# A change to a kernel

A Trainium2 kernel in raw Bass. Each change is traced through the code before it is run; then its result is given, and at the end why.

## The inputs

From the reference program:

~~~python
D_MODEL = 1024
BATCH = 1
SEQ = 128
DEPTH = 1
DEC_BATCH = 1
DEC_SEQ = 512
PAST_LEN = 128
GRID_W = 64
HEAD_DIM = 64
A_HEADS = 8
A_KV_HEADS = 2
A_WINDOW = 128
A_BLOCK = 128
B_HEADS = 8
NA_ROWS = 8
NA_COLS = 16
D_FF = -(-8 * D_MODEL // (3 * 256)) * 256
ROPE_BASE = 10000.0
RMS_EPS = 1e-6
NEG = -1e30
A_Q = A_HEADS * HEAD_DIM
A_KV = A_KV_HEADS * HEAD_DIM
B_W = B_HEADS * HEAD_DIM
D_IN = A_Q + 2 * A_KV + 3 * B_W + 2 * D_MODEL
SPLITS = [A_Q, A_Q + A_KV, A_Q + 2 * A_KV, A_Q + 2 * A_KV + B_W,
          A_Q + 2 * A_KV + 2 * B_W, A_Q + 2 * A_KV + 3 * B_W,
          A_Q + 2 * A_KV + 3 * B_W + D_MODEL]
kernel_name = "hybrid_dit_window_natten_prefix_step"
_drawn_inputs = setup_inputs
def setup_inputs(seed: int = 0) -> dict:
    key = jax.random.key(seed)
    ks = jax.random.split(key, 26)
    f32 = jnp.float32
    nrm = lambda k, s: jax.random.normal(k, s, dtype=f32)
    return {
        "x_prompt": nrm(ks[0], (BATCH, SEQ, D_MODEL)),
        "x_sample": nrm(ks[1], (DEC_BATCH, DEC_SEQ, D_MODEL)),
        "cache_a_k": nrm(ks[2], (DEC_BATCH, DEPTH, PAST_LEN, A_KV_HEADS, HEAD_DIM)),
        "cache_a_v": nrm(ks[3], (DEC_BATCH, DEPTH, PAST_LEN, A_KV_HEADS, HEAD_DIM)),
        "cache_b_k": nrm(ks[4], (DEC_BATCH, DEPTH, PAST_LEN, B_HEADS, HEAD_DIM)),
        "cache_b_v": nrm(ks[5], (DEC_BATCH, DEPTH, PAST_LEN, B_HEADS, HEAD_DIM)),
        "c": nrm(ks[6], (DEC_BATCH, D_MODEL)),
        "c_ctx": nrm(ks[7], (D_MODEL,)),
        "w_ada": nrm(ks[8], (DEPTH, D_MODEL, 6 * D_MODEL)) * (0.5 * D_MODEL ** -0.5),
        "b_ada": nrm(ks[9], (DEPTH, 6 * D_MODEL)) * 0.02,
        "g_attn": 1.0 + 0.05 * nrm(ks[10], (DEPTH, D_MODEL)),
        "w_in": nrm(ks[11], (DEPTH, D_MODEL, D_IN)) * D_MODEL ** -0.5,
        "q_norm_a": 1.0 + 0.05 * nrm(ks[12], (DEPTH, HEAD_DIM)),
        "k_norm_a": 1.0 + 0.05 * nrm(ks[13], (DEPTH, HEAD_DIM)),
        "q_norm_b": 1.0 + 0.05 * nrm(ks[14], (DEPTH, HEAD_DIM)),
        "k_norm_b": 1.0 + 0.05 * nrm(ks[15], (DEPTH, HEAD_DIM)),
        "sink_a": nrm(ks[16], (DEPTH, A_HEADS)),
        "rpb_b": 0.1 * nrm(ks[17], (DEPTH, B_HEADS, 2 * NA_ROWS - 1, 2 * NA_COLS - 1)),
        "w_out_a": nrm(ks[18], (DEPTH, A_Q, D_MODEL)) * A_Q ** -0.5,
        "w_out_b": nrm(ks[19], (DEPTH, B_W, D_MODEL)) * B_W ** -0.5,
        "w_o": nrm(ks[20], (DEPTH, D_MODEL, D_MODEL)) * D_MODEL ** -0.5,
        "g_ffn": 1.0 + 0.05 * nrm(ks[21], (DEPTH, D_MODEL)),
        "w_gate": nrm(ks[22], (DEPTH, D_MODEL, D_FF)) * D_MODEL ** -0.5,
        "w_up": nrm(ks[23], (DEPTH, D_MODEL, D_FF)) * D_MODEL ** -0.5,
        "w_down": nrm(ks[24], (DEPTH, D_FF, D_MODEL)) * D_FF ** -0.5,
    }
def setup_inputs(seed=0):
    import zlib
    import numpy as np
    out = dict(_drawn_inputs(seed))
    spreads = {}
    factors = {'cache_a_k': 7.559,
     'cache_a_v': 6.153,
     'cache_b_k': 5.789,
     'cache_b_v': 4.335,
     'q_norm_a': 8.0,
     'q_norm_b': 8.0,
     'sink_a': 64.0,
     'rpb_b': 8.0,
     'g_ffn': 3.932}
    for name, (base, spread) in spreads.items():
        noise = np.random.default_rng([zlib.crc32(name.encode()), seed]).standard_normal(out[name].shape)
        drawn = base * np.exp(spread * noise) if base else spread * noise
        out[name] = __import__('jax').numpy.asarray(drawn.astype(out[name].dtype))
    for name, factor in factors.items():
        out[name] = (out[name] * factor).astype(out[name].dtype)
    return out
~~~

## The kernel

This version passes the check below. Parts that the changes do not touch are left out, as marked.

~~~python
import numpy as np
import concourse.bass as bass
from concourse import mybir
from contextlib import ExitStack, contextmanager
P = 128
D_MODEL, D_FF = 1024, 2816
CTX, LAT = 128, 512
T = CTX + LAT
TH = T // 2
KT = D_MODEL // P
GRID_W, HD = 64, 64
ROWS = LAT // GRID_W
# ... lines 13 to 20 left out
RING = 4
N_QKV = 18
U_GATE = N_QKV
N_GATE = 8
N_GATE_ATT = 7
U_OUT = U_GATE + N_GATE
U_MERGE = U_OUT + 4
U_WO = U_MERGE + 12
# ... lines 29 to 33 left out
N_SEVEN = KT - SEVEN_N
def split_count(u):
    return u + 1 if u < U_SEVEN else u + 1 - 3 * N_SEVEN
def pe_count(u):
    if u < U_SEVEN:
        return u + 1
    if u < U_WO:
        return U_SEVEN + (u - U_SEVEN) // 3 + 1
    return u + 1 - 2 * N_SEVEN
SHIFT1, SCALE1, GATE1, SHIFT2, SCALE2, GATE2 = range(6)
# ... lines 44 to 51 left out
JOBS = []
# ... lines 53 to 62 left out
    i, half = tile_of(f)
# ... lines 64 to 68 left out
    return sum(f is None for _, f, _ in JOBS[:j])
# ... lines 70 to 82 left out
N_ADA2, ADA2_SLOTS = 4 * KT, 5
ADA2_OF = [0, 0, 0, 1, 2, 1, 1, 1, 1, 0, 0, 2, 2, 0, 1, 2, 2, 0]
ADA2_QKV = sum(ADA2_OF)
ADA2_A = 7
V_BADA, V_GATTN, V_GFFN, V_GAIN, V_SINK, N_VEC = 0, 48, 56, 64, 68, 76
C_IDENT, C_HEADS, C_ONE, C_SEL, C_COS, C_SIN, C_MASK, N_CONST = 0, 128, 130, 131, 133, 645, 1157, 1669
ADA_GRP, ADA_N = 4, 2 * P
QA, KA, QB, KB = 0, 4, 5, 9
N_QK = 13
# ... lines 92 to 97 stand in the diff
TR_QA, TR_KA, TR_QB, TR_KB, N_TR = 0, 5, 7, 12, 17
TURN_QA, TURN_QB, TURN_KB = [1, 2, 7, 3, 0], [5, 4, 6, 5, 4], [0, 1, 2, 0, 1]
ST_QA, ST_KA, ST_QB, ST_KB, N_STAT = 0, 40, 50, 90, 130
class Chain:
    def __init__(self, eng, sem):
        self.eng, self.sem, self.n, self.loop = eng, sem, 0, 0
    def mark(self, ins):
        ins.then_inc(self.sem, 1)
        self.n += 1
# ... lines 107 to 117 left out
def hybrid_dit_program(nc, x_t, c_t, w_ada1, w_ada, w_main, vecs, consts, cache_ka,
# ... lines 119 to 123 left out
    with ctx:
        def sb(name, shape, dt=F32, scope=ctx):
            return scope.enter_context(nc.sbuf_tensor(name, shape, dt))
        def sem(name):
            return ctx.enter_context(nc.semaphore(name))
        vec = sb("vec", [P, N_VEC])
        cst = sb("cst", [P, C_COS])
        mod = sb("mod", [P, 48 * 2])
        gain = sb("gain", [P, 2 * KT * 2])
        small = sb("small", [P, 64])
# ... lines 134 to 140 stand in the diff
        stat_sd = sb("stat_sd", [P, N_STAT])
        stat_r = sb("stat_r", [P, N_STAT])
        stage = sb("stage", [P, RING, 1024])
        w_hi = sb("w_hi", [P, RING, 1024], F32R)
        w_lo = sb("w_lo", [P, RING, 1024], F32R)
        h_hi = sb("h_hi", [P, KT, T], F32R)
        h_lo = sb("h_lo", [P, KT, T], F32R)
        s0 = ExitStack()
        scr = sb("scr", [P, 10 * T], scope=s0)
        def scr_tile(i):
            return scr[:, i * T:(i + 1) * T]
        sq = [scr_tile(i) for i in range(KT)]
        acc = scr_tile(2)
        rbc = scr_tile(3)
# ... lines 155 to 164 stand in the diff
        rope_s, rope_m = scr[:, 0:512], scr[:, 512:1024]
        ada_sb = [scr[:, 5760 + i * ADA_N:5760 + (i + 1) * ADA_N] for i in (0, 1)]
        ta, tb = scr_tile(0), scr_tile(1)
        ft_sb, ft_second = scr_tile(3), scr_tile(4)
        late, kept = scr_tile(4), [scr_tile(6 + i) for i in range(4)]
# ... lines 170 to 183 left out
        with ExitStack() as s1:
            x = sb("x", [P, KT * T], scope=s1)
            qk = sb("qk", [P, N_QK, T], scope=s1)
            va = sb("va", [P, 5, P], scope=s1)
            vb = sb("vb", [P, 4, 512], scope=s1)
            vbz = sb("vbz", [P, 2, 512], scope=s1)
# ... lines 190 to 192 left out
            cvb = sb("cvb", [P, 512], scope=s1)
            cossin = sb("cossin", [P, 2 * LAT], scope=s1)
            cos, sin = cossin[:, 0:LAT], cossin[:, LAT:2 * LAT]
# ... lines 196 to 207 stand in the diff
            junk_late = qk_flat[:, 2048:3072]
            ada1_st = ([qk[:, :, :].rearrange("p a t -> p (a t)")[:, i * 2048:(i + 1) * 2048] for i in range(4)]
                       + [vf[:, :, :].rearrange("p a t -> p (a t)")[:, 0:2048]])
# ... lines 211 to 238 left out
        ps = ctx.enter_context(nc.psum_tensor("ps", [P, 8, 512], F32))
        ident, heads1, one1 = cst[:, C_IDENT:C_IDENT + P], cst[:, C_HEADS:C_HEADS + 2], cst[:, C_ONE:C_ONE + 1]
        sel = cst[:, C_SEL:C_SEL + 2]
        def slot_ps(s):
            return ps[:, 2 * s:2 * s + 2, 0:TH]
        def halves(tile):
            return tile.rearrange("p (a b) -> p a b", a=2)
# ... lines 246 to 256 left out
        pool_set = sem("pool_set")
# ... lines 258 to 261 left out
        ada_dve = sem("ada_dve")
        mod1 = sem("mod1")
# ... lines 264 to 270 stand in the diff
        hi_done, lo_done, pe_unit = sem("hi_done"), sem("lo_done"), sem("pe_unit")
        act_read = sem("act_read")
# ... lines 273 to 275 left out
        cbc_moved = sem("cbc_moved")
# ... lines 277 to 279 left out
        bb_zero = sem("bb_zero")
        score_done, ttr_done, exp_done, norm_done, t_done, pt_done, pv_done, o_done = (
            sem(n) for n in ("score_done", "ttr_done", "exp_done", "norm_done", "t_done", "pt_done", "pv_done", "o_done"))
# ... lines 283 to 290 left out
        left_hi, left_lo, left_used = ({op: sem(f"{kind}_{op}") for op in LEFT} for kind in ("hi", "lo", "used"))
# ... lines 292 to 294 left out
        t_sum, t_hi_done, t_ready = sem("t_sum"), sem("t_hi_done"), sem("t_ready")
        p1_copied, c11_done, v_done, c22_done, c12_done, c21_done = (
# ... lines 297 to 304 stand in the diff
            if mixer == "A":
                k = qk[r, KA, :]
                if blk == 0:
                    return [(384, k[:, 0:CTX])]
                n = blk - 1
                keys = [k[:, CTX + 128 * (n - 1):CTX + 128 * n]] if n else []
# ... lines 311 to 324 left out
        def value_parts(mixer, t, blk, hh):
            lo = columns(mixer, t, blk)[0]
            if mixer == "A":
                c = slice(hh * HD, (hh + 1) * HD)
                if blk == 0:
                    return [(lo, P, va[:, 0, c])]
                n = blk - 1
                tiles = ([va[:, n, c]] if n else []) + [cva[:, c], va[:, n + 1, c]]
                tiles += [va[:, n + 2, c]] if n < 3 else []
                return [(lo + P * i, P, v) for i, v in enumerate(tiles)]
            c = slice(t * P + hh * HD, t * P + (hh + 1) * HD)
            if blk == 0:
                return [(0, P, vb[:, 0, c])]
            ctxp = [(0, P, cvb[:, c])]
            if blk == 1:
                return ctxp + [(192, P, vb[:, 1, c]), (64, P, vbz[:, 0, c])]
# ... lines 341 to 359 stand in the diff
            if p in (0, FIRST_B) or (p < FIRST_B and n >= 2 * ADA2_A) or n >= 2 * (N_ADA2 - ADA2_QKV):
                return None
            return ADA2_QKV + n // 2, n % 2
        ADA2_LATE = ADA2_QKV + ADA2_A
        def ada2_slot(a):
            return a % ADA2_SLOTS if a < ADA2_QKV else 3 + a % 2 if a < ADA2_LATE else ADA2_SLOTS + (a - ADA2_LATE) % 2
        def ada2_unit(a):
            if a >= ADA2_LATE:
                return late_unit[(a - ADA2_LATE) % 2]
# ... lines 369 to 376 stand in the diff
            return 2 + k if k <= 2 else 6 + k % 2
        X_BY_SP, X_BY_ACT = (0, 2, 4, 5, 6, 7), (1, 3)
# ... lines 379 to 434 left out
        def _(sp):
# ... lines 436 to 493 left out
            def load_bias(t, j):
                sp.dma_start(bb[:, j, :, 128:384], rpb[t, j, :, :, :]).then_inc(bias_in[j], 16)
            for p in range(N_PAIRS):
                if p == 2 * ADA2_A:
                    sp.wait_ge(bb_zero, 1)
                    for j in range(4):
                        load_bias(0, j)
                mixer, t, blk = PAIRS[p]
                if mixer == "B" and blk and t < 3:
                    sp.wait_ge(ttr_done, 2 * p + 2)
                    load_bias(t + 1, blk - 1)
                if p == FIRST_B - 2:
                    load_ada2(ADA2_LATE)
# ... lines 507 to 516 stand in the diff
                if u == U_WO + RING:
# ... lines 518 to 539 left out
        @block.gpsimd
# ... lines 541 to 552 stand in the diff
                u, n = JOB_UNIT + 2 * j, job_half(j) * P
                pool.wait_ge(*unit_arrived(u + 1))
                pool.dma_start(left_stage("S1", j), w_main[u + 1, :, n:2 * n], accum_op=ALU.add).then_inc(s1_sum, 16)
# ... lines 556 to 563 left out
            def s2(j):
                pool.wait_ge(*sum_made("S1", j))
# ... lines 566 to 605 left out
        def _(act):
# ... lines 607 to 610 left out
            def h_tile(n, k, norm, cols):
# ... lines 612 to 615 left out
                for kind, part in ((0, slice(0, CTX)), (1, slice(max(cols.start, CTX), cols.stop))):
# ... lines 617 to 620 left out
                    ins = act.activation(h32[:, part], xn[k % 2][:, part], ACT.Identity,
                                         bias=mod[:, s:s + 1], scale=gain[:, g:g + 1])
# ... lines 623 to 748 left out
            for i in (3, 4):
# ... lines 750 to 787 stand in the diff
                    w = P // ROWS
# ... lines 789 to 818 stand in the diff
                act.activation(m_hi[:, n, :], gates[2 * n] if n < 4 else ta, ACT.Copy, scale=0.5).then_inc(mhi_done, 1)
            def gate_t_high(t):
                act.wait_ge(t_sum, t + 1)
                act.activation(gt_high[t], gt_full[t], ACT.Copy).then_inc(t_hi_done, 1)
            def gate_high(op, i):
# ... lines 824 to 826 left out
                act.activation(w_hi[:, slot, w], gate_stage(op, i), ACT.Copy).then_inc(left_hi[op], 1)
# ... lines 828 to 1050 left out
        def _(dve):
# ... lines 1052 to 1097 left out
            def ada2_part(a, v):
                if not v:
                    dve.wait_ge(ada2_in[ada2_slot(a)], ada2_arrived(a))
                ada_sum(a, 2 * KT + a, ada2_unit(a), v)
# ... lines 1102 to 1162 left out
            for u in range(3, N_QKV):
# ... lines 1164 to 1194 left out
                    rope_when(KA, TR_KA + 1)
                for _ in range(ADA2_OF[u]):
# ... lines 1197 to 1263 stand in the diff
                dve.wait_ge(yhi_done, k + 1)
                dve.tensor_tensor(y_lo[:, k, :], x[:, k * T:(k + 1) * T], y_hi[:, k, :].bitcast(F32),
                                  ALU.subtract).then_inc(y_ready, 1)
            split_lo(U_GATE + N_GATE_ATT + RING, (U_GATE + N_GATE_ATT) % RING)
# ... lines 1268 to 1277 stand in the diff
                    ins = dve.scalar_tensor_tensor(out=halves(dst), in0=halves(dst), scalar=1.0, in1=slot_ps(slot),
                                                   op0=ALU.add, op1=ALU.mult)
# ... lines 1280 to 1282 left out
            def merged_low(n):
                ga = gates[2 * n] if n < 4 else ta
                dve.wait_ge(mhi_done, n + 1)
                dve.scalar_tensor_tensor(out=m_lo[:, n, :], in0=ga, scalar=0.5, in1=m_hi[:, n, :].bitcast(F32),
                                         op0=ALU.mult, op1=ALU.subtract).then_inc(m_ready, 1)
# ... lines 1288 to 1337 left out
                dve.tensor_tensor(gate_stage("S1", i), gate_stage("A21", i), gate_stage("A22", i), ALU.add).then_inc(s1_own, 1)
# ... lines 1339 to 1341 left out
                dve.tensor_tensor(gate_stage("S2", i), gate_stage("S3", i), gate_stage("A22", i), ALU.add).then_inc(s2_own, 1)
# ... lines 1343 to 1352 left out
                dve.tensor_tensor(g_c11, gate_product("A12", i), g_p1, ALU.add).then_inc(c11_done, 1)
            def gate_u2_v(i):
                dve.wait_ge(left_used["S2"], i + 1)
                own.mark(dve.tensor_tensor(g_c21, gate_product("S2", i), g_p1, ALU.subtract))
                own.wait()
                dve.tensor_tensor(g_v, gate_product("S1", i), g_c21, ALU.add).then_inc(v_done, 1)
# ... lines 1359 to 1389 left out
            for i in range(N_SEVEN):
                more = i + 1 < N_SEVEN
# ... lines 1392 to 1431 left out
            for j in range(4):
                split_lo(U_WO + j + RING, (U_WO + j) % RING)
                dve.wait_ge(pe_unit, pe_count(U_WO + j))
                add_gated(j, j, GATE1).then_inc(dve_read, 1)
                dve.wait_ge(sq_done, KT + j + 1)
                if j == 1:
                    dve.tensor_tensor(acc, scr_tile(0), scr_tile(1), ALU.add).then_inc(sum2_done, 2)
                elif j > 1:
                    dve.wait_ge(sum2_done, j)
# ... lines 1441 to 1447 stand in the diff
                    dst = x[:, at + t0:at + t1]
                    ins = dve.scalar_tensor_tensor(out=dst, in0=ps[:, 2 * slot + half, t0:t1], scalar=mod[:, g:g + 1],
                                                   in1=dst, op0=ALU.mult, op1=ALU.add)
                ins.then_inc(x1_done, 1)
            def sum_half(half, n):
                i = 4 * half + n - 4
                dve.wait_ge(sq_done, KT + 4 + i + 1)
                dve.wait_ge(sum2_done, 4 + i)
                a = acc[:, half * TH:(half + 1) * TH]
                dve.tensor_tensor(a, a, sq2[i % 4], ALU.add).then_inc(sum2_done, 1)
# ... lines 1458 to 1505 left out
            def y_low(f):
                i, half = tile_of(f)
                end = TH if i < half else T
# ... lines 1509 to 1560 left out
                dve.tensor_tensor(left_stage("S1", j), left_stage("S1", j), left_stage("A22", j), ALU.add).then_inc(s1_own, 1)
# ... lines 1562 to 1564 left out
                dve.tensor_tensor(left_stage("S2", j), left_stage("A11", j), left_stage("S1", j), ALU.add).then_inc(s2_own, 1)
# ... lines 1566 to 1574 left out
                dve.tensor_tensor(by_half[:, H_C11, :], of_product("A12"), by_half[:, H_P1, :], ALU.add).then_inc(c11_done, 1)
            def u2_v_c12(j):
                dve.wait_ge(left_used["S2"], nth(j))
                own.mark(dve.tensor_tensor(by_half[:, H_U, :], of_product("S2"), by_half[:, H_P1, :], ALU.subtract))
                own.wait()
                dve.tensor_tensor(by_half[:, H_V, :], of_product("S1"), by_half[:, H_U, :], ALU.add).then_inc(v_done, 1)
# ... lines 1581 to 1682 left out
        def _(pe):
            def k_products(out, w_slot, wk, r_hi, r_lo, rk, start, stop):
                w = slice(wk * P, (wk + 1) * P)
                for n, (wt, rt) in enumerate(((w_hi, r_hi), (w_hi, r_lo), (w_lo, r_hi))):
                    for half in range(2):
                        ins = pe.matmul(out[:, half, :], wt[:, w_slot, w], rt[:, rk, half * TH:(half + 1) * TH],
                                        start=start and n == 0, stop=stop and n == 2)
                return ins
            def unit(slot, w_slot, r_hi, r_lo, nk=KT, before=None):
                for k in range(nk):
                    if before:
                        before(k)
                    ins = k_products(slot_ps(slot), w_slot, k, r_hi, r_lo, k, k == 0, k == nk - 1)
                return ins
# ... lines 1697 to 1851 left out
                turn_b(B_KB, i)
# ... lines 1853 to 1882 stand in the diff
                for c in range(len(parts[0])):
                    for hh in range(2):
# ... lines 1885 to 1922 stand in the diff
                    t = slice(TH, T) if op == "S4" else slice(0, TH)
                    return (h_hi, h_lo)[part][:, k + (0 if op == "A11" else 4), t]
                return (gt_high, gt_low)[part][("S1", "S2", "S3", "A22").index(op)][:, k, :]
# ... lines 1926 to 1932 stand in the diff
                for op in GATE_ORDER:
                    pe.wait_ge(*free[op])
                    pe.wait_ge(left_lo[op], i + 1)
                    if i == 0 and op not in ("A11", "A12", "S4"):
                        pe.wait_ge(t_ready, ("S1", "S2", "S3", "A22").index(op) + 1)
# ... lines 1938 to 1944 left out
            for n in range(KT):
# ... lines 1946 to 1951 stand in the diff
                    u = U_MERGE + 3 * (n - 4)
                    for m in range(2):
                        pe.wait_ge(lo_done, u + 1)
                        pe.wait_ge(dve_read, 3)
                        unit(2 + m, u % RING, h_hi, h_lo).then_inc(pe_unit, 1)
# ... lines 1957 to 1961 left out
                for k in range(KT):
                    if n < SEVEN_N:
                        if k == 0:
                            pe.wait_ge(lo_done, u + 1)
# ... lines 1966 to 1972 stand in the diff
                            pe.wait_ge(out_lo, 2 * (n - SEVEN_N) + k // 4 + 1)
                        slot, wk = 0, (k + 4) % 8
# ... lines 1975 to 1981 stand in the diff
            for j in (2, 3):
                pe.wait_ge(lo_done, split_count(U_WO + j))
                unit(j, (U_WO + j) % RING, m_hi, m_lo).then_inc(pe_unit, 1)
# ... lines 1985 to 1996 left out
            for half in range(2):
                for j in range(4):
                    if not half:
                        pe.wait_ge(lo_done, split_count(U_WO + 4 + j))
# ... lines 2001 to 2007 stand in the diff
            for half in range(2):
                for j in range(4):
                    if not half:
                        pe.wait_ge(lo_done, split_count(U_FFN + j))
# ... lines 2012 to 2014 left out
                    if half:
                        ins.then_inc(pe_unit, 1)
                    elif j == 1:
                        rms2_stats(1)
            for m in range(2):
                pe.wait_ge(lo_done, split_count(U_FFN + 4 + m))
# ... lines 2021 to 2057 left out
            for j in range(len(JOBS)):
                if j == 0:
                    free = dict(A11=(a32_done, 2), S1=(a32_done, 2), A12=(a32_done, 2), S4=(a32_done, 2),
                                S2=(silu_done, 3), S3=(silu_done, 3), A22=(a32_done, 3))
                else:
                    free = dict(A11=(p1_copied, nth(j - 1)), S1=(v_done, nth(j - 1)), A12=(c11_done, nth(j - 1)), S4=(c12_done, nth(j - 1)),
# ... lines 2064 to 2074 left out
def _main_units(w_in, w_out_a, w_out_b, w_o, w_gate, w_up, w_down):
    head_cols = np.arange(A_HEADS * HD).reshape(2, 4, HD).transpose(1, 0, 2).reshape(-1)
    win = _tiles(w_in)
    def rows(w, per):
# ... lines 2079 to 2097 left out
    half = HD // 4
# ... lines 2099 to 2130 left out
def kernel(x_prompt, x_sample, cache_a_k, cache_a_v, cache_b_k, cache_b_v, c, c_ctx, w_ada, b_ada, g_attn, w_in,
# ... lines 2132 to 2163 left out
    for name, v in arrays.items():
        arrays[name] = v = np.ascontiguousarray(v)
        args.append(nc.dram_tensor(name, v.shape, mybir.dt.from_np(v.dtype), kind="ExternalInput").ap())
    for name, shape in outs.items():
        args.append(nc.dram_tensor(name, shape, mybir.dt.from_np(f), kind="ExternalOutput").ap())
# ... lines 2169 to 2175 left out
~~~

## The check

Each version is built for the chip and then run in the instruction-level simulator with its race detector on. The run must end, and the outputs must be finite and agree with the reference within bounds. A version can fail by a data race, a semaphore race, a deadlock, NaN or inf, wrong values, a read of memory that it has not written, or a refusal by the build. The simulator fills memory that was never written with NaN and refuses most reads of bytes that still belong to an earlier tile.

## Change 1, to the kernel above

~~~diff
--- before.py
+++ after.py
@@ -92,6 +92,7 @@
 B_QA, B_KV, B_QB, B_KB, B_VB = range(5)
 BLOCKS = [(0, 4, 512), (4, 2, 256), (6, 4, 512), (10, 4, 512), (14, 4, 512)]
 N_ACC = 5 * len(BLOCKS)
+N_GATE_READ = 2 * N_GATE_ATT + 1
 BANKS = [3, 0, 1, 2, 5, 4, 6, 7]
 def acc_bank(b, i):
     return BANKS[(5 * b + i) % 8]
@@ -134,7 +135,7 @@
         eps, rms_sd, rms_r = small[:, 0:1], small[:, 1:6], small[:, 6:11]
         rms2_sd, rms2_r = small[:, 40:46], small[:, 46:52]
         nsink = small[:, 11:19]
-        nmax, rsum, rinv = (small[:, 20 + 4 * i:24 + 4 * i] for i in range(3))
+        nmax, rsum, rinv = small[:, 20:28], small[:, 28:36], small[:, 36:40]
         scale_b = sb("scale_b", [P, KT])
         csilu = sb("csilu", [P, 2 * KT * 2])
         cpad = sb("cpad", [P, KT, 32])
@@ -155,10 +156,8 @@
         xn = [scr_tile(4), scr_tile(5)]
         h32_first = [scr_tile(6), scr_tile(7)]
         sq2 = [scr[:, i * TH:(i + 1) * TH] for i in range(4)]
-        s_neg = [scr[:, i * 520:i * 520 + 513] for i in (0, 1)]
-        e_sb = [scr[:, 1040 + i * 520:1040 + i * 520 + 513] for i in (0, 1)]
-        p_sb = [scr[:, 2080 + i * 512:2080 + (i + 1) * 512] for i in (0, 1)]
-        pt_sb = [scr[:, 3104 + i * 512:3104 + (i + 1) * 512] for i in (0, 1)]
+        s_neg = [scr[:, i * 516 + 1:i * 516 + 514] for i in range(8)]
+        e_sb = [scr[:, i * 516:i * 516 + 513] for i in range(8)]
         qsq = [scr[:, 4096 + i * 512:4096 + (i + 1) * 512] for i in range(3)]
         ksq = scr[:, 1024:1024 + T]
         vst = scr[:, 4128:6176].rearrange("p (n d) -> p n d", n=4)
@@ -196,12 +195,16 @@
             amask = sb("amask", [P, 512], scope=s1)
             bb = sb("bb", [P, 4, 2, 384], scope=s1)
             vf = sb("vf", [P, 5, T], scope=s1)
-            gates = [scr_tile(7), scr_tile(8), scr_tile(9)] + [vf[:, i, :] for i in range(5)]
+            pt_end = sb("pt_end", [P, 768], scope=s1)
+            gates = [vf[:, 0, :], scr_tile(8), scr_tile(9), scr_tile(7)] + [vf[:, i, :] for i in range(1, 5)]
             bb_flat = bb[:, :, :, :].rearrange("p a b c -> p (a b c)")
             cbc, junk = bb_flat[:, 0:2048], bb_flat[:, 2048:3072]
             vf_flat = vf[:, :, :].rearrange("p a t -> p (a t)")
             tq = [vf_flat[:, i * 512:(i + 1) * 512] for i in range(5)]
             tka = vf_flat[:, 2560:3200]
+            pt_sb = dict(A=[[x[:, 2560:3072], pt_end[:, 0:512]], [vf_flat[:, 640:1152], vf_flat[:, 1152:1664]]],
+                         B=[[amask[:, 0:384], va[:, 1:4, :].rearrange("p a d -> p (a d)")],
+                            [pt_end[:, 0:384], pt_end[:, 384:768]]])
             qk_flat = qk[:, :, :].rearrange("p a t -> p (a t)")
             cbc_late = [qk_flat[:, 0:1024], cossin[:, :]]
             late_unit = [qk_flat[:, 1024:2048], vf_flat[:, 1920:2944]]
@@ -264,7 +267,7 @@
         mod2 = sem("mod2")
         sq_done = sem("sq_done")
         sum_done = sem("sum_done")
-        x1_done, sum2_done, wo_half = sem("x1_done"), sem("sum2_done"), sem("wo_half")
+        x1_done, sum2_done, first_half = sem("x1_done"), sem("sum2_done"), sem("first_half")
         rms_ss, rms_sqrt, rms_rec, rms_bc, rbc_done = (sem(n) for n in
                                                        ("rms_ss", "rms_sqrt", "rms_rec", "rms_bc", "rbc_done"))
         xn_done, h32_done, hhi_done, h_ready = (sem(n) for n in ("xn_done", "h32_done", "hhi_done", "h_ready"))
@@ -297,8 +300,11 @@
             sem(n) for n in ("p1_copied", "c11_done", "v_done", "c22_done", "c12_done", "c21_done"))
         dve_own = sem("dve_own")
         out_hi, out_lo, gate_s3_sum = sem("out_hi"), sem("out_lo"), sem("gate_s3_sum")
-        PAIRS = [(mixer, t, blk) for mixer in "AB" for t in range(4) for blk in range(5)]
+        PAIRS = [("A", t + j, (blk, (blk + 2) % 5 if blk < 2 else (0, 1, 4)[blk - 2])[j])
+                 for t in (0, 2) for blk in range(5) for j in range(2)]
+        PAIRS += [("B", t, blk) for t in range(4) for blk in range(5)]
         N_PAIRS = len(PAIRS)
+        N_STEPS = N_PAIRS // 2
         FIRST_B = N_PAIRS // 2
         def score_parts(mixer, t, blk, hh):
             r = slice(hh * HD, (hh + 1) * HD)
@@ -341,19 +347,11 @@
             if blk == 4:
                 return ctxp + [(128, P, vb[:, 3, c]), (192, P, vbz[:, 1, c])]
             return ctxp + [(128, P, vb[:, blk - 1, c]), (256, P, vb[:, blk, c])]
-        GATE_FIRST = 3
-        GATE_STEPS, due = [], 0
-        for p in range(N_PAIRS):
-            due += N_GATE_ATT * KT - GATE_FIRST
-            GATE_STEPS.append([])
-            while due >= N_PAIRS and GATE_FIRST + sum(map(len, GATE_STEPS)) < N_GATE_ATT * KT:
-                step = divmod(GATE_FIRST + sum(map(len, GATE_STEPS)), KT)
-                if step[1] == 0 and GATE_STEPS[-1]:
-                    break
-                GATE_STEPS[-1].append(step)
-                due -= N_PAIRS
-        def gate_steps(p):
-            return GATE_STEPS[p]
+        GATE_STEPS, CHUNKS = [], [(g, half, k) for g in range(N_GATE_ATT) for half in range(2) for k in range(KT)]
+        GATE_FIRST, CHUNKS = CHUNKS[:KT], CHUNKS[KT:]
+        for n in (4, 4, 8, 4, 4, 4, 4, 8, 4, 4) + (4, 4, 8, 4, 4, 8, 4, 4, 8, 8):
+            GATE_STEPS.append(CHUNKS[:n])
+            CHUNKS = CHUNKS[n:]
         SPLIT_HI_LATER, SPLIT_LO_LATER = 1, 2
         def ada2_sum(p):
             n = p - 1 if p < FIRST_B else p - FIRST_B - 1 + 2 * ADA2_A
@@ -369,8 +367,10 @@
             return x[:, ada2_slot(a) * 1024:(ada2_slot(a) + 1) * 1024]
         def ada2_arrived(a):
             return 16 * sum(ada2_slot(b) == ada2_slot(a) for b in range(a + 1))
-        def gate_ended(p):
-            return next((g for g, k in gate_steps(p) if k == KT - 1), None) if p >= 0 else None
+        def half_ended(i):
+            return next(((g, half) for g, half, k in GATE_STEPS[i] if k == KT - 1), None) if i >= 0 else None
+        def gate_ended(i):
+            return half_ended(i)[0] if half_ended(i) and half_ended(i)[1] else None
         def grid_cols(tile):
             return tile[:, CTX:T].rearrange("p (c r) -> p r c", r=ROWS)
         def ada_bank(k):
@@ -507,10 +507,10 @@
                     load_ada2(ADA2_LATE + 1)
                 if ada2_sum(p) and ada2_sum(p)[1] and ada2_sum(p)[0] + 2 < (ADA2_LATE if p < FIRST_B else N_ADA2):
                     load_ada2(ada2_sum(p)[0] + 2)
-                g = gate_ended(p - SPLIT_LO_LATER)
+                g = gate_ended(p // 2 - SPLIT_LO_LATER) if p % 2 else None
                 if g is not None:
                     load_next(U_GATE + g + 2 * RING)
-            late = sum(gate_ended(p) is not None for p in range(N_PAIRS - SPLIT_LO_LATER, N_PAIRS))
+            late = sum(gate_ended(i) is not None for i in range(N_STEPS - SPLIT_LO_LATER, N_STEPS))
             for u in range(U_GATE + N_GATE_ATT - late + 2 * RING, U_WO):
                 load_next(u)
             for u in range(U_WO, JOB_UNIT):
@@ -541,12 +541,12 @@
         def _(pool):
             nc.gpsimd.memset(cpad[:, :, :], 0.0).then_inc(cpad_zero, 1)
             nc.gpsimd.memset(eps, RMS_EPS).then_inc(pool_set, 1)
-            nc.gpsimd.memset(vbz[0:64, :, :], 0.0).then_inc(pool_set, 1)
             pool.wait_ge(score_done, 2 * 10)
             pool.wait_ge(rope_done, 5)
             for v in range(2):
                 ins = nc.gpsimd.tensor_copy(cbc_late[v], cbc[:, v * D_MODEL:(v + 1) * D_MODEL])
             ins.then_inc(cbc_moved, 1)
+            nc.gpsimd.memset(vbz[0:64, :, :], 0.0).then_inc(pool_set, 1)
             pool.wait_ge(x1_done, 8)
             pool.dma_start(y_t.rearrange("p k t -> p (k t)"), x[:, :]).then_inc(x_out, 16)
             def s1(j):
@@ -750,38 +750,35 @@
                 take_turned(TR_KB + i, TURN_KB[i], KB, i, V_GAIN + 3)
             act.activation(small[:, 52:53], eps, ACT.Exp)
             take_vb()
-            def take_gate(g):
-                act.wait_ge(pe_unit, U_GATE + g + 1)
-                if g == 0:
+            def take_gate(g, half):
+                act.wait_ge(*((pe_unit, U_GATE + g + 1) if half else (first_half, g + 1)))
+                if g == 1:
                     act.wait_ge(v_out, 16 * ROWS)
                 if g >= 6:
                     act.wait_ge(ada_dve, N_ADA2)
-                act.activation(halves(gates[g]), slot_ps(3), ACT.Tanh, scale=0.5).then_inc(act_read, 1)
-            def exps(p):
+                act.activation(gates[g][:, half * TH:(half + 1) * TH], ps[:, 7, 0:TH], ACT.Tanh, scale=0.5).then_inc(act_read, 1)
+            def exp(p, hh):
                 mixer, t, blk = PAIRS[p]
                 lo, hi = columns(*PAIRS[p])
                 end = hi + 1 if mixer == "A" else hi
-                for hh in range(2):
-                    r = 2 * p + hh
-                    act.wait_ge(ttr_done, r + 1)
-                    if p:
-                        act.wait_ge(norm_done, r - 1)
-                    act.activation(e_sb[hh][:, lo:end], s_neg[hh][:, lo:end], ACT.Exp, bias=nmax[:, r % 4:r % 4 + 1],
-                                   scale=-1.0, accum_out=rsum[:, r % 4:r % 4 + 1]).then_inc(exp_done, 1)
-            def copy_pt(p):
-                for hh in range(2):
-                    r = 2 * p + hh
-                    act.wait_ge(t_done, r + 1)
-                    if p:
-                        act.wait_ge(pv_done, p)
-                    whole = len(value_parts(*PAIRS[p], hh)) * P
-                    act.activation(pt_sb[hh][:, 0:whole], ps[:, 2 + hh, 0:whole], ACT.Copy).then_inc(pt_done, 1)
+                r = 2 * p + hh
+                act.wait_ge(ttr_done, r + 1)
+                if p >= 4:
+                    act.wait_ge(norm_done, r - 7)
+                act.activation(e_sb[r % 8][:, lo:end], s_neg[r % 8][:, lo:end], ACT.Exp, bias=nmax[:, r % 8:r % 8 + 1],
+                               scale=-1.0, accum_out=rsum[:, r % 8:r % 8 + 1]).then_inc(exp_done, 1)
+            def copy_pt(p, hh):
+                act.wait_ge(t_done, 2 * p + hh + 1)
+                if p >= 2:
+                    act.wait_ge(pv_done, p - 1)
+                whole = len(value_parts(*PAIRS[p], hh)) * P
+                act.activation(pt_sb[PAIRS[p][0]][p % 2][hh][:, 0:whole], ps[:, 4 + hh, 0:whole], ACT.Copy).then_inc(pt_done, 1)
             def take_output(p):
                 mixer, t, blk = PAIRS[p]
-                act.wait_ge(pv_done, p + 1)
+                act.wait_ge(pv_done, p // 2 * 2 + 2)
                 tile = t if mixer == "A" else 4 + t
                 y = x[:, tile * T:(tile + 1) * T]
-                o = ps[:, 4 + p % 2, 0:P]
+                o = ps[:, 6, p % 2 * P:(p % 2 + 1) * P]
                 if mixer == "A" or blk == 0:
                     ins = act.activation(y[:, blk * P:(blk + 1) * P], o, ACT.Copy)
                 else:
@@ -789,30 +786,43 @@
                     dst = y[:, CTX:T].rearrange("p (r c) -> p r c", r=ROWS)[:, :, (blk - 1) * w:blk * w]
                     ins = act.activation(dst, o.rearrange("p (c r) -> p r c", r=ROWS), ACT.Copy)
                 ins.then_inc(o_done, 1)
-            exps(0)
+            exp(0, 0)
+            exp(0, 1)
             split_next(17)
-            exps(1)
-            for p in range(N_PAIRS):
-                copy_pt(p)
-                if p:
-                    take_output(p - 1)
-                if p + 2 < N_PAIRS:
-                    exps(p + 2)
-                if gate_ended(p) is not None:
-                    take_gate(gate_ended(p))
-                g = gate_ended(p - SPLIT_HI_LATER)
+            exp(1, 0)
+            exp(1, 1)
+            take_gate(0, 0)
+            for i in range(N_STEPS):
+                a, b = 2 * i, 2 * i + 1
+                more = i + 1 < N_STEPS
+                copy_pt(a, 0)
+                copy_pt(a, 1)
+                if more:
+                    exp(a + 2, 0)
+                copy_pt(b, 0)
+                copy_pt(b, 1)
+                if more:
+                    exp(a + 2, 1)
+                    exp(b + 2, 0)
+                if half_ended(i):
+                    take_gate(*half_ended(i))
+                if more:
+                    exp(b + 2, 1)
+                take_output(a)
+                take_output(b)
+                g = gate_ended(i - SPLIT_HI_LATER)
                 if g is not None:
                     split_hi(U_GATE + g + RING, (U_GATE + g) % RING)
-            take_output(N_PAIRS - 1)
-            for p in range(N_PAIRS - SPLIT_HI_LATER, N_PAIRS):
-                g = gate_ended(p)
+            for i in range(N_STEPS - SPLIT_HI_LATER, N_STEPS):
+                g = gate_ended(i)
                 if g is not None:
                     split_hi(U_GATE + g + RING, (U_GATE + g) % RING)
             act.wait_ge(out_kv, 64)
             for k in range(KT):
                 act.wait_ge(o_done, N_PAIRS)
                 act.activation(y_hi[:, k, :], x[:, k * T:(k + 1) * T], ACT.Copy).then_inc(yhi_done, 1)
-            take_gate(N_GATE_ATT)
+            act.wait_ge(pe_unit, U_GATE + N_GATE_ATT + 1)
+            act.activation(halves(gates[N_GATE_ATT]), slot_ps(0), ACT.Tanh, scale=0.5).then_inc(act_read, 1)
             split_hi(U_GATE + N_GATE_ATT + RING, (U_GATE + N_GATE_ATT) % RING)
             def merged_high(n):
                 act.wait_ge(m32_done, n + 1)
@@ -1197,67 +1207,77 @@
                     ada2_part(summed, 0)
                     ada2_part(summed, 1)
                     summed += 1
+            sink_of = {}
             def negate_scores(p):
                 mixer, t, blk = PAIRS[p]
                 lo, hi = columns(*PAIRS[p])
-                if mixer == "A" and blk == 0:
-                    for hh in range(2):
-                        head = t + 4 * hh
-                        dve.tensor_copy(s_neg[hh][:, 512:513], nsink[:, head:head + 1])
                 for hh in range(2):
                     r = 2 * p + hh
                     dve.wait_ge(score_done, r + 1)
+                    if p >= 4:
+                        dve.wait_ge(t_done, r - 7)
                     if mixer == "A":
                         col = ST_QA + 8 * blk + 2 * t + hh
                         head = t + 4 * hh
+                        if sink_of.get(r % 8) != head:
+                            sink_of[r % 8] = head
+                            dve.tensor_copy(s_neg[r % 8][:, 512:513], nsink[:, head:head + 1])
                         m0 = P if blk < 2 else 0
                         add, scale, init = amask[:, m0:m0 + hi - lo], stat_r[:, col:col + 1], nsink[:, head:head + 1]
                     else:
                         if blk and not hh:
                             dve.wait_ge(bias_in[blk - 1], 16 * (t + 1))
                         add, scale, init = bb[:, max(blk - 1, 0), hh, lo:hi], -1.0, BIG
-                    dve.tensor_tensor_reduce(out=s_neg[hh][:, lo:hi], in0=ps[:, hh, lo:hi], in1=add, scale=scale,
+                    dve.tensor_tensor_reduce(out=s_neg[r % 8][:, lo:hi], in0=ps[:, r % 4, lo:hi], in1=add, scale=scale,
                                              scalar=init, op0=ALU.add, op1=ALU.min,
-                                             accum_out=nmax[:, r % 4:r % 4 + 1]).then_inc(ttr_done, 1)
+                                             accum_out=nmax[:, r % 8:r % 8 + 1]).then_inc(ttr_done, 1)
             def normalise(p):
                 lo, hi = columns(*PAIRS[p])
-                q = 2 * p % 4
+                q, r = 2 * p % 4, 2 * p % 8
                 dve.wait_ge(exp_done, 2 * p + 2)
-                own.mark(dve.reciprocal(rinv[:, q:q + 2], rsum[:, q:q + 2]))
+                own.mark(dve.reciprocal(rinv[:, q:q + 2], rsum[:, r:r + 2]))
                 own.wait()
-                if p:
-                    dve.wait_ge(t_done, 2 * p)
                 for hh in range(2):
-                    dve.tensor_scalar(p_sb[hh][:, lo:hi], e_sb[hh][:, lo:hi], rinv[:, q + hh:q + hh + 1], None,
-                                      ALU.mult).then_inc(norm_done, 1)
+                    e = e_sb[r + hh][:, lo:hi]
+                    dve.tensor_scalar(e, e, rinv[:, q + hh:q + hh + 1], None, ALU.mult).then_inc(norm_done, 1)
+            def modulation2(p):
+                if not ada2_sum(p):
+                    return
+                ada2_part(*ada2_sum(p))
+                if ada2_sum(p) == (ADA2_LATE - 1, 1):
+                    dve.wait_ge(cbc_moved, 1)
+                    dve.wait_ge(ada_dve, ADA2_LATE)
+                    dve.memset(bb[:, :, :, 0:128], 0.0).then_inc(bb_zero, 1)
+                if ada2_sum(p) == (N_ADA2 - 1, 1):
+                    dve.wait_ge(ada_dve, N_ADA2)
+                    for v in range(2):
+                        at = 2 * KT * SCALE2 + v
+                        ins = dve.scalar_tensor_tensor(out=gain[:, 16 + v:32:2], in0=mod[:, at:at + 2 * KT - 1:2],
+                                                       scalar=1.0, in1=vec[:, V_GFFN:V_GFFN + KT], op0=ALU.add,
+                                                       op1=ALU.mult)
+                    ins.then_inc(mod2, 1)
             negate_scores(0)
-            normalise(0)
             negate_scores(1)
             split_lo(N_QKV - 1 + RING, (N_QKV - 1) % RING)
-            for p in range(N_PAIRS):
-                if p + 1 < N_PAIRS:
-                    normalise(p + 1)
-                if p + 2 < N_PAIRS:
-                    negate_scores(p + 2)
-                if ada2_sum(p):
-                    ada2_part(*ada2_sum(p))
-                    if ada2_sum(p) == (ADA2_LATE - 1, 1):
-                        dve.wait_ge(cbc_moved, 1)
-                        dve.wait_ge(ada_dve, ADA2_LATE)
-                        dve.memset(bb[:, :, :, 0:128], 0.0).then_inc(bb_zero, 1)
-                    if ada2_sum(p) == (N_ADA2 - 1, 1):
-                        dve.wait_ge(ada_dve, N_ADA2)
-                        for v in range(2):
-                            at = 2 * KT * SCALE2 + v
-                            ins = dve.scalar_tensor_tensor(out=gain[:, 16 + v:32:2], in0=mod[:, at:at + 2 * KT - 1:2],
-                                                           scalar=1.0, in1=vec[:, V_GFFN:V_GFFN + KT], op0=ALU.add,
-                                                           op1=ALU.mult)
-                        ins.then_inc(mod2, 1)
-                g = gate_ended(p - SPLIT_LO_LATER)
+            normalise(0)
+            normalise(1)
+            for i in range(N_STEPS):
+                a, b = 2 * i, 2 * i + 1
+                more = i + 1 < N_STEPS
+                if more:
+                    negate_scores(a + 2)
+                    negate_scores(b + 2)
+                modulation2(a)
+                if more:
+                    normalise(a + 2)
+                modulation2(b)
+                if more:
+                    normalise(b + 2)
+                g = gate_ended(i - SPLIT_LO_LATER)
                 if g is not None:
                     split_lo(U_GATE + g + RING, (U_GATE + g) % RING)
-            for p in range(N_PAIRS - SPLIT_LO_LATER, N_PAIRS):
-                g = gate_ended(p)
+            for i in range(N_STEPS - SPLIT_LO_LATER, N_STEPS):
+                g = gate_ended(i)
                 if g is not None:
                     split_lo(U_GATE + g + RING, (U_GATE + g) % RING)
             for k in range(KT):
@@ -1268,10 +1288,10 @@
             def merge(n):
                 if n < 4:
                     u, ga, gb, s = U_OUT + n, gates[2 * n], gates[2 * n + 1], (2, 0)[n % 2]
-                    read = N_ACC + N_GATE
+                    read = N_ACC + N_GATE_READ
                 else:
                     u, ga, gb, s = U_MERGE + 3 * (n - 4) + 2, ta, tb, (0, 2)[n % 2]
-                    read = N_ACC + N_GATE + 2 * (n - 3)
+                    read = N_ACC + N_GATE_READ + 2 * (n - 3)
                 dve.wait_ge(act_read, read)
                 dve.wait_ge(pe_unit, pe_count(u))
                 for dst, slot in ((ga, s), (gb, s + 1)):
@@ -1441,7 +1461,7 @@
                     dve.tensor_tensor(acc, acc, scr_tile(j % 2), ALU.add).then_inc(sum2_done, 1)
             def add_half(half, n):
                 slot = n - 4
-                dve.wait_ge(*((pe_unit, pe_count(U_WO + n)) if half else (wo_half, n - 3)))
+                dve.wait_ge(*((pe_unit, pe_count(U_WO + n)) if half else (first_half, N_GATE_ATT + n - 3)))
                 for t0, t1, kind in (((0, CTX, 0), (CTX, TH, 1)) if not half else ((0, TH, 1),)):
                     at = n * T + half * TH
                     g = (GATE1 * KT + n) * 2 + kind
@@ -1853,30 +1873,31 @@
             block_unit(B_VB, 3)
             def scores(p):
                 mixer, t, blk = PAIRS[p]
-                if p:
-                    pe.wait_ge(ttr_done, 2 * p)
+                if p >= 2:
+                    pe.wait_ge(ttr_done, 2 * p - 2)
                 parts = [score_parts(mixer, t, blk, hh) for hh in range(2)]
                 tile = (QA if mixer == "A" else QB) + t
                 for c in range(len(parts[0])):
                     for hh in range(2):
                         rows = slice(hh * HD, (hh + 1) * HD)
                         at, keys = parts[hh][c]
-                        ins = pe.matmul(ps[:, hh, at:at + keys.shape[1]], qk[rows, tile, blk * P:(blk + 1) * P], keys,
-                                        start=True, stop=True)
+                        ins = pe.matmul(ps[:, 2 * (p % 2) + hh, at:at + keys.shape[1]], qk[rows, tile, blk * P:(blk + 1) * P],
+                                        keys, start=True, stop=True)
                         if c == len(parts[0]) - 1:
                             ins.then_inc(score_done, 1)
             def transposes(p):
-                if p:
-                    pe.wait_ge(pt_done, 2 * p)
                 for hh in range(2):
-                    pe.wait_ge(norm_done, 2 * p + hh + 1)
+                    r = 2 * p + hh
+                    if p:
+                        pe.wait_ge(pt_done, r - 1)
+                    pe.wait_ge(norm_done, r + 1)
                     for c, (at, n, _) in enumerate(value_parts(*PAIRS[p], hh)):
-                        ins = pe.transpose(ps[0:n, 2 + hh, c * P:(c + 1) * P], p_sb[hh][:, at:at + n], ident)
+                        ins = pe.transpose(ps[0:n, 4 + hh, c * P:(c + 1) * P], e_sb[r % 8][:, at:at + n], ident)
                     ins.then_inc(t_done, 1)
             def outputs(p):
                 parts = [value_parts(*PAIRS[p], hh) for hh in range(2)]
                 if p >= 2:
-                    pe.wait_ge(o_done, p - 1)
+                    pe.wait_ge(o_done, p // 2 * 2)
                 if p == FIRST_B:
                     pe.wait_ge(v_in, 16 * 3)
                     pe.wait_ge(pool_set, 2)
@@ -1885,38 +1906,49 @@
                         if c == 0:
                             pe.wait_ge(pt_done, 2 * p + hh + 1)
                         _, n, v = parts[hh][c]
-                        ins = pe.matmul(ps[hh * HD:(hh + 1) * HD, 4 + p % 2, 0:P], v, pt_sb[hh][0:n, c * P:(c + 1) * P],
+                        ins = pe.matmul(ps[hh * HD:(hh + 1) * HD, 6, p % 2 * P:(p % 2 + 1) * P], v,
+                                        pt_sb[PAIRS[p][0]][p % 2][hh][0:n, c * P:(c + 1) * P],
                                         start=c == 0, stop=c == len(parts[0]) - 1)
                 ins.then_inc(pv_done, 1)
-            def gate_step(g, k):
+            def gate_chunk(g, half, k):
                 if k == 0:
-                    pe.wait_ge(lo_done, U_GATE + g + 1)
-                    pe.wait_ge(act_read, N_ACC + g)
-                ins = k_products(slot_ps(3), (U_GATE + g) % RING, k, h_hi, h_lo, k, k == 0, k == KT - 1)
+                    if not half:
+                        pe.wait_ge(lo_done, U_GATE + g + 1)
+                    pe.wait_ge(act_read, N_ACC + 2 * g + half)
+                w = slice(k * P, (k + 1) * P)
+                for n, (wt, rt) in enumerate(((w_hi, h_hi), (w_hi, h_lo), (w_lo, h_hi))):
+                    ins = pe.matmul(ps[:, 7, 0:TH], wt[:, (U_GATE + g) % RING, w], rt[:, k, half * TH:(half + 1) * TH],
+                                    start=k == 0 and n == 0, stop=k == KT - 1 and n == 2)
                 if k == KT - 1:
-                    ins.then_inc(pe_unit, 1)
+                    ins.then_inc(pe_unit if half else first_half, 1)
             pe.wait_ge(cache_in, 16 * 6)
             pe.wait_ge(rope_done, 5)
             pe.wait_ge(tr_used, N_TR)
             scores(0)
             pe.wait_ge(act_read, N_ACC)
-            for k in range(GATE_FIRST):
-                gate_step(0, k)
             scores(1)
-            for p in range(N_PAIRS):
-                transposes(p)
-                if p:
-                    outputs(p - 1)
-                if p + 2 < N_PAIRS:
-                    scores(p + 2)
-                for g, k in gate_steps(p):
-                    gate_step(g, k)
-            outputs(N_PAIRS - 1)
-            pe.wait_ge(pt_done, 2 * N_PAIRS)
+            for chunk in GATE_FIRST:
+                gate_chunk(*chunk)
+            scores(2)
+            scores(3)
+            for i in range(N_STEPS):
+                a, b = 2 * i, 2 * i + 1
+                n = len(GATE_STEPS[i]) // 2
+                transposes(a)
+                for chunk in GATE_STEPS[i][:n]:
+                    gate_chunk(*chunk)
+                transposes(b)
+                for chunk in GATE_STEPS[i][n:]:
+                    gate_chunk(*chunk)
+                outputs(a)
+                outputs(b)
+                if i + 2 < N_STEPS:
+                    scores(a + 4)
+                    scores(b + 4)
+            pe.wait_ge(ttr_done, 2 * N_PAIRS)
             g = N_GATE_ATT
             pe.wait_ge(lo_done, U_GATE + g + 1)
-            pe.wait_ge(act_read, N_ACC + g)
-            unit(3, (U_GATE + g) % RING, h_hi, h_lo).then_inc(pe_unit, 1)
+            unit(0, (U_GATE + g) % RING, h_hi, h_lo).then_inc(pe_unit, 1)
             pe.wait_ge(o_done, N_PAIRS)
             def gate_right(op, part, k):
                 if op in ("A11", "A12", "S4"):
@@ -1926,7 +1958,7 @@
             def gate_products(i):
                 n = SEVEN_N + i
                 if i == 0:
-                    free = {op: (act_read, N_ACC + N_GATE + 2) for op in ("A11", "S1", "A12", "S2")}
+                    free = {op: (act_read, N_ACC + N_GATE_READ + 2) for op in ("A11", "S1", "A12", "S2")}
                 else:
                     free = dict(A11=(c12_done, i), S1=(c22_done, i), A12=(c21_done, i), S2=(dve_read, n - 1))
                 free.update(S4=(dve_read, n), S3=(dve_read, n), A22=(dve_read, n))
@@ -1946,6 +1978,8 @@
                 s = (2, 0)[n % 2] if n < 4 else (0, 2)[n % 2]
                 if n < 4:
                     u = U_OUT + n
+                    if n == 1:
+                        pe.wait_ge(act_read, N_ACC + N_GATE_READ)
                     if n >= 2:
                         pe.wait_ge(dve_read, n - 1)
                 elif n < SEVEN_N:
@@ -1966,7 +2000,7 @@
                         if n == 0:
                             pe.wait_ge(y_ready, k + 1)
                             if k == 4:
-                                pe.wait_ge(act_read, N_ACC + N_GATE)
+                                pe.wait_ge(act_read, N_ACC + 2 * N_GATE_ATT)
                         slot, wk = u % RING, k
                     else:
                         if k % 4 == 0:
@@ -1975,7 +2009,7 @@
                     ins = k_products(slot_ps(s + k // 4), slot, wk, y_hi, y_lo, k, k % 4 == 0, k % 4 == 3)
                 ins.then_inc(pe_unit, 1)
             m_arrives = lambda k: pe.wait_ge(m_ready, k + 1)
-            pe.wait_ge(act_read, N_ACC + N_GATE + 8)
+            pe.wait_ge(act_read, N_ACC + N_GATE_READ + 8)
             pe.wait_ge(lo_done, split_count(U_WO + 1))
             pair((0, 1), (U_WO % RING, (U_WO + 1) % RING), m_hi, m_lo, KT, m_arrives)
             pe.wait_ge(dve_read, KT)
@@ -2001,7 +2035,7 @@
                         pe.wait_ge(dve_read, KT + j + 1)
                     middle = (lambda: rms2_stats(0)) if half and j == 0 else None
                     ins = half_unit(j, half, U_WO + 4 + j, m_hi, m_lo, middle=middle)
-                    ins.then_inc(pe_unit if half else wo_half, 1)
+                    ins.then_inc(pe_unit if half else first_half, 1)
                     if half and j == 0:
                         pe.wait_ge(x1_done, 2)
                         rms2_broadcast(0)
~~~

### Trace

1. The diff, in order.
 - Constant `N_GATE_READ = 15`.
 - `nmax` and `rsum` grow to 8 columns, while `rinv` stays at 4 (small 20:40).
 - `s_neg` and `e_sb` become eight slots of 516 in `scr`, shifted by one element.
 - `pt_end` is new, `gates` is permuted, and `pt_sb` moves into x, vf, amask, va and pt_end.
 - `wo_half` becomes `first_half`.
 - `PAIRS` for A is interleaved, and `GATE_STEPS` is now in half gates per step of two pairs.
 - SP takes its gate loads at odd p.
 - Pool clears `vbz` later.
 - The ACT, DVE and PE attention loops are reordered. PSUM use: scores in banks 0-3, transposes in 4-5, outputs in 6, gates in 7.
 - The `act_read` thresholds and the `first_half` offset are adjusted.

2. Slots in `scr`. Slot 7 is 3612:4128, below `vst` at 4128. Exp reads base+1+lo and writes base+lo. The sink sits at base+513, while `e_sb` ends at base+512, so the sink survives. The rewrite for r waits `t_done` r-7, the transpose of r-8, which follows its exp. For p=4, r=8, that is `t_done` 1. Closed.

3. `nmax` column r%8 is rewritten by the reduce of r+8, behind the same `t_done` wait. `rsum` is rewritten by the exp of r, behind `norm_done` r-7, so the reciprocal of r-8 is past. Small 20:28, 28:36 and 36:40 end where 40:46 begins. Closed.

4. Do PSUM banks meet?
 - Scores of p use banks 2(p%2)+hh and wait `ttr_done` 2p-2, the last reader p-2.
 - Transposes wait `pt_done` r-1, the copy of r-2.
 - Outputs a and b wait `o_done` 2i, and `take_output` waits `pv_done` 2i+2, so ACT never reads bank 6 while PE writes it. The second pair's start flag clears bits and not data, as the Trainium skill's PSUM page says.
 - Gate chunk (g, half) waits `act_read` N_ACC+2g+half, one take per half. All banks close.

5. The new `pt_sb` homes.
 - x 2560:3072 lies in ada2 slot 2, used only for a<16, which is summed before attention. y tile 4 is written from p=20 on, after `pv_done` 22.
 - vf 640:1664 is needed until outputs(19). Gate 4 first writes it in step 12, after a later PE chunk.
 - amask is last read by the reduce of p=19, ahead of the norms that `transposes(20)` needs.
 - va 1:4 is last read by outputs(19), ahead of `transposes(20)` in PE order, and the PSUM page states that matmuls complete in program order.
 - pt_end for p=21 waits `pv_done` 20. A needs at most 4×128=512 columns and B needs 384.
 - The hidden waits of `load_ada2` on qk 1024:2048 cannot be checked: pair 18 is now (A,2,4), whose query columns lie at 1792:1920.

6. `vbz` is cleared by Pool before its second `pool_set`. PE waits `pool_set` 2 at FIRST_B=20, and Pool needs only `score_done` 20 and `rope_done` 5. No cycle there.

7. Gate chunk arithmetic. There are 7×2×8=112 chunks, and 8 go to `GATE_FIRST`. A steps take 48 and B steps 56, 104 in all. Halves end at i=1 (0,1), 2 (1,0), 4 (1,1), 6 (2,0), 7 (2,1), 9 (3,0), 11 (3,1), 12 (4,0), 14 (4,1), 15 (5,0), 17 (5,1), 18 (6,0), 19 (6,1). The takes number 14, and the last whole gate makes 15, which equals `N_GATE_READ`.

8. First trips for a cycle. ACT does exp of pairs 0 and 1, then `take_gate(0, 0)` on `first_half` 1, which PE gives after chunks that need N_ACC and `lo_done` 19. PE scores(2) needs `ttr_done` 2 and scores(3) needs 4, both given by DVE. In step 0 ACT copies pair 0 and does exp(2,0), copies pair 1, then exp(2,1), exp(3,0) and exp(3,1). DVE normalise(2) needs `exp_done` 6 and normalise(3) needs 8. In step 1 negate(4) needs `score_done` 9, given at the end of PE step 0. The first trips run through.

9. Does any ACT gate wait depend on a later DVE step? `take_gate` holds `if g >= 6: act.wait_ge(ada_dve, N_ADA2)`, with N_ADA2=32. `ADA2_OF` sums to 16, so ADA2_LATE=23. For p≥20, n=p-21+14=p-7, valid below 32. Part (31,1) therefore falls at p=38, which is `modulation2(a)` of step i=19; (31,0) is p=37.

10. When is `ada_dve` raised? The body of `ada_sum` is left out. DVE itself waits `ada_dve` ADA2_LATE right after part (22,1), before clearing bb, and N_ADA2 right after (31,1), before reading both columns of `mod`. Those waits protect both v parts only if the increment comes once per a, on v=1. So 32 is reached at p=38.

11. ACT step 18, with a=36 and b=37: the copies, exp(38,0), exp(38,1), exp(39,0), then `if half_ended(i): take_gate(*half_ended(i))` with (6,0). Here g=6, so ACT stops on `ada_dve` 32. Only afterwards stands `exp(b + 2, 1)`, that is exp(39,1), the 80th `exp_done`.

12. DVE step 18: negate(38), negate(39), modulation2(36), normalise(38) on `exp_done` 78 (met), modulation2(37) giving (31,0), then `normalise(b + 2)` = normalise(39), waiting `exp_done` 2·39+2=80. That value needs exp(39,1), behind ACT's blocked wait. Part (31,1) lies in DVE step 19, behind normalise(39). ACT waits for DVE step 19 and DVE waits for ACT's last exp.

13. Can another engine break the ring? `ada_dve` is raised by the DVE sums and `exp_done` only by ACT's exp. Both queues are in order. The version before waited similarly, but all its exps for pairs up to p+2 preceded `take_gate`, and gate 6 ended at the last pair, so no exp remained behind it.

14. SP at odd p takes a gate load two steps late. Its bias load for the next t is wanted by a reduce two steps further on, so it adds no earlier cycle.

15. Weighing. Memory and bank use close on the printed lines, apart from the hidden wait for qk. The ring at step 18 holds on every schedule if `ada_dve` rises with v=1, as its own waits imply. The forecast is a standstill in the second-last attention step. The residual doubt is the unprinted increment.

Verdict before the run: it deadlocks (chance of passing: 12 in 100).

### Result

The version deadlocked.

~~~text
DeadlockException: Deadlock detected!
simulate(): machine quiescent with 42 timeline(s) still parked — deadlock:
  core 0 I-1699: parked on SemWait { wait: SyncWait { sync_type: semaphore, id: 143, ant_name: Some("ada_dve"), wait_mode: sem_ge_imm, wait_value: Some(32), wait_reg: None }, receive_overhead_ns: 8 }
  core 0 I-251: parked on SemWait { wait: SyncWait { sync_type: semaphore, id: 161, ant_name: Some("lo_done"), wait_mode: sem_ge_imm, wait_value: Some(28), wait_reg: None }, receive_overhead_ns: 0 }
  core 0 I-3941: parked on SemWait { wait: SyncWait { sync_type: semaphore, id: 180, ant_name: Some("exp_done"), wait_mode: sem_ge_imm, wait_value: Some(80), wait_reg: None }, receive_overhead_ns: 7 }
[cut]
~~~

## Trying a fix

Steps 11 and 12 found this ring: `ada_dve` 32 is ACT's wait in `take_gate(6, 0)`, `exp_done` 80 DVE's in `normalise(39)`. Gate 6 overlays only `late_unit[1]`, last used by sum 30, so 31 suffices; the full wait moves behind the last exp.

~~~diff
--- before.py
+++ after.py
@@ -756,5 +756,5 @@
                     act.wait_ge(v_out, 16 * ROWS)
                 if g >= 6:
-                    act.wait_ge(ada_dve, N_ADA2)
+                    act.wait_ge(ada_dve, N_ADA2 - 1)
                 act.activation(gates[g][:, half * TH:(half + 1) * TH], ps[:, 7, 0:TH], ACT.Tanh, scale=0.5).then_inc(act_read, 1)
             def exp(p, hh):
@@ -819,4 +819,5 @@
                     split_hi(U_GATE + g + RING, (U_GATE + g) % RING)
             act.wait_ge(out_kv, 64)
+            act.wait_ge(ada_dve, N_ADA2)
             for k in range(KT):
                 act.wait_ge(o_done, N_PAIRS)
~~~

Part (30,1) is `modulation2(36)`, ahead of `normalise(38)` and `normalise(39)`, so count 31 needs no later exp. Sum 31 reads `late_unit[0]` in `qk`, outside gate 6. Count 32 comes in DVE step 19 and now guards the `y_hi` copies, as the old wait did. The doubt is the hidden wait of `load_ada2` on the `qk` columns of pair 18, and what the standstill hid in the merge; both weigh less than the closed ring. Chance of passing: 77 in 100.

The patched version passed the check.

The pass shows that a count of 31 before gate 6, with 32 before the `y_hi` copies, ends the standstill in the simulator; no chip ran it. "overlays only `late_unit[1]`" is too wide: gate 6 also covers columns of `tq[3]` and `tq[4]`. That 31 suffices rests on the printed unit of sum 31, `late_unit[0]`; the body of `ada_sum` is left out. That the second wait is needed is a guess, as the home of `y_hi` is left out. The patch cures the ring, and gives nothing up: the version that deadlocked also placed those copies behind count 32.

## Why change 1 failed

Queues run in order, so a wait placed ahead of an exp may not need a sum that the other queue makes only after using that exp; the printed loops break this rule in step 18. In the passing starting kernel gate 6 ended at the last pair, with no exp behind its wait.

A chip would likely hang too (not run): the printed waits are circular, the Trainium skill's PSUM page states that the ScalarE and VectorE queues are strict FIFO, and its page on debugging hangs lists unsatisfiable semaphore waits as a cause.

The trace in hindsight. Steps 9 to 12 decided it, and the recount bears them out. One side remark is false. Step 14 says the next bias load is "wanted by a reduce two steps further on": it is wanted at pair p+5, which is two steps on from an even p but three from an odd one. Step 10 rested on the left-out body of `ada_sum`; the park and the pass of the patched version fit its inference of one increment per sum. Step 5 left open the late loads into `qk`. The patched version leaves them where they were and met no complaint there, and a simulator pass settles nothing about the chip.

To carry over. When a gate read that waits on another engine's sums is moved in front of an exp, work out which sum the gate's tile needs and in which step that sum is made, and check that no wait before it in the summing engine's queue needs that exp, directly or through another engine.
